# A change to a kernel

A Trainium2 kernel in raw Bass. Each change is traced through the code before it is run; then its result is given, and at the end why.

## The inputs

From the reference program:

~~~python
D_MODEL = 1024
BATCH = 1
SEQ = 2048
DEPTH = 1
CHUNK = 64
N_META = 16
HEAD_DIM = 64
N_Q_HEADS = 16
N_KV_HEADS = 2
Q_PER_KV = N_Q_HEADS // N_KV_HEADS
ATTN_WIDTH = N_Q_HEADS * HEAD_DIM
KV_WIDTH = N_KV_HEADS * HEAD_DIM
WINDOW = 128
WINDOW_CHUNKS = WINDOW // CHUNK
ROT_DIM = HEAD_DIM // 4
ROPE_THETA = 500000.0
POOL_WINDOWS = (2, 4, 8, 16)
N_POOL_GROUPS = len(POOL_WINDOWS)
POOL_WIDTH = D_MODEL
POOL_GROUP_DIM = POOL_WIDTH // N_POOL_GROUPS
MIX_WIDTH = ATTN_WIDTH + POOL_WIDTH
SPLIT_SIZES = (ATTN_WIDTH, KV_WIDTH, KV_WIDTH, ATTN_WIDTH, POOL_WIDTH, POOL_WIDTH)
IN_WIDTH = sum(SPLIT_SIZES)
SPLIT_POINTS = tuple(int(s) for s in np.cumsum(SPLIT_SIZES)[:-1])
EPS = 1e-6
NEG_INF = -1e30
kernel_name = "hymba_swa_sink_pool_hybrid"
_drawn_inputs = setup_inputs
def setup_inputs(seed: int = 0) -> dict:
    key = jax.random.key(seed)
    ks = jax.random.split(key, 9)
    f32 = jnp.float32
    x = jax.random.normal(ks[0], (BATCH, SEQ, D_MODEL), f32)
    meta_tokens = jax.random.normal(ks[1], (N_META, D_MODEL), f32)
    norm_gain = 1.0 + 0.02 * jax.random.normal(ks[2], (DEPTH, D_MODEL), f32)
    w_in = jax.random.normal(ks[3], (DEPTH, D_MODEL, IN_WIDTH), f32) * (D_MODEL ** -0.5)
    attn_sinks = jax.random.normal(ks[4], (DEPTH, N_Q_HEADS), f32)
    w_pool = jax.random.normal(ks[5], (DEPTH, N_POOL_GROUPS, POOL_GROUP_DIM, POOL_GROUP_DIM), f32) * (POOL_GROUP_DIM ** -0.5)
    pool_scale = 1.0 + 0.1 * jax.random.normal(ks[6], (DEPTH, POOL_WIDTH), f32)
    w_out = jax.random.normal(ks[7], (DEPTH, MIX_WIDTH, D_MODEL), f32) * (MIX_WIDTH ** -0.5)
    final_norm_gain = 1.0 + 0.02 * jax.random.normal(ks[8], (D_MODEL,), f32)
    return {"x": x, "meta_tokens": meta_tokens, "norm_gain": norm_gain, "w_in": w_in,
            "attn_sinks": attn_sinks, "w_pool": w_pool, "pool_scale": pool_scale,
            "w_out": w_out, "final_norm_gain": final_norm_gain}
def setup_inputs(seed=0):
    import zlib
    import numpy as np
    out = dict(_drawn_inputs(seed))
    spreads = {}
    factors = {'meta_tokens': 2.77, 'norm_gain': 5.472, 'attn_sinks': 8.0, 'final_norm_gain': 2.996}
    for name, (base, spread) in spreads.items():
        noise = np.random.default_rng([zlib.crc32(name.encode()), seed]).standard_normal(out[name].shape)
        drawn = base * np.exp(spread * noise) if base else spread * noise
        out[name] = jnp.asarray(drawn.astype(out[name].dtype))
    for name, factor in factors.items():
        out[name] = (out[name] * factor).astype(out[name].dtype)
    return out
~~~

## The kernel

This version passes the check below. Parts that the changes do not touch are left out, as marked.

~~~python
from contextlib import ExitStack
import numpy as np
import concourse.bass as bass
from concourse import mybir
F32 = mybir.dt.float32
F32R = mybir.dt.float32r
ACT = mybir.ActivationFunctionType
ALU = mybir.AluOpType
AXX = mybir.AxisListType.X
P = 128
D = 1024
KT = D // P
SEQ = 2048
META = 16
CH = 64
HD = 64
HALVES = 2
TOK = SEQ // HALVES
NTT = TOK // P
NCH = TOK // CH
TB = 512
NTB = TOK // TB
HT = 8
PT = 8
NG = 4
KEYS = META + 2 * CH
KPITCH = KEYS + META
META0 = 2 * CH
EPS = 1e-6
SOFTMAX_STEPS = 3
WARM = 20
# ... lines 32 to 38 stand in the diff
TPG = NTT // TG
# ... lines 40 to 47 stand in the diff
        arena = ctx.enter_context(nc.sbuf_tensor("arena", [P, (229344 - base - 64) // 4], F32))
        cursor = [base]
        def at(offset, name, shape, dt=F32):
            return nc.alloc_sbuf_tensor_at(name, shape, dt, offset=offset)
        def place(name, shape, dt=F32):
            size = 4 * int(np.prod(shape[1:]))
            offset = cursor[0]
            cursor[0] += (size + 31) // 32 * 32
            return at(offset, name, shape, dt), offset
        zh, zh_at = place("zh", [P, NTT, KT, P], F32R)
        zl, zl_at = place("zl", [P, NTT, KT, P], F32R)
        rows_in = [at(offset + 4 * TPG * D, name, [P, TPG, D]) for name, offset in (("rows0", zh_at), ("rows1", zl_at))]
# ... lines 60 to 72 stand in the diff
        swapped = at(pool_at + 12288, "swapped", [P, TOK])
        junk = at(pool_at + 12288, "junk", [P, D])
        r_at = cursor[0]
        pth, pth_at = place("pth", [P, 2, TB], F32R)
        ptl, _ = place("ptl", [P, 2, TB], F32R)
        probs = at(pth_at, "probs", [P, 4, 2 * KEYS])
        ptm, _ = place("ptm", [P, TB], F32R)
        qh, _ = place("qh", [P, HT * CH], F32R)
        ql, _ = place("ql", [P, HT * CH], F32R)
        kmask, _ = place("kmask", [P, 2, CH])
        km, _ = place("km", [P, META])
        kms, _ = place("kms", [P, META])
        kmm, _ = place("kmm", [P, 2, META])
        vm, _ = place("vm", [P, META])
        vmm, _ = place("vmm", [P, 2 * META])
        mprod, _ = place("mprod", [P, 2 * P])
        assert cursor[0] <= r_at + 4 * 4096
        xr = at(r_at, "xr", [P, 4, D])
        cursor[0] = r_at + 4 * 4096
        ubuf, u_at = place("ubuf", [P, PRE + TOK])
        rotsrc = at(u_at, "rotsrc", [P, TOK])
# ... lines 94 to 101 stand in the diff
        vl, _ = place("vl", [P, 4, HD], F32R)
        vmeta, _ = place("vmeta", [P, P], F32R)
        ident, _ = place("ident", [P, P])
        halo, _ = place("halo", [P, PT, META])
        zm, _ = place("zm", [P, KT, 2, META], F32R)
        cst, _ = place("cst", [P, 32])
        rotm, _ = place("rotm", [P, 2, META])
        stat, _ = place("stat", [P, 72])
        small, _ = place("small", [P, 16])
        assert cursor[0] <= 229344, cursor[0]
        sinks, pscale = cst[:, 10:18], cst[:, 18:26]
        wh, wl = wsplit[:, :, 0, :], wsplit[:, :, 1, :]
# ... lines 114 to 119 left out
        ps = ctx.enter_context(nc.psum_tensor("ps", [P, 8, TB], F32))
        OB, SPARE, PB = 4, 5, (6, 7)
        def sem(name):
            return ctx.enter_context(nc.semaphore(name))
# ... lines 124 to 128 left out
        rot_tab = sem("rot_tab")
# ... lines 130 to 136 left out
        z_ssq, z_std, z_rstd, z_norm, z_t, z_hi, z_lo = (sem("z_" + n) for n in ("ssq", "std", "rstd", "norm", "t", "hi", "lo"))
        w_hi, w_lo, c_used = sem("w_hi"), sem("w_lo"), sem("c_used")
        pb_done = [sem(f"pb_done{i}") for i in range(2)]
        pb_free = [sem(f"pb_free{i}") for i in range(2)]
        rot_in, rot_sw, rot_sin, rot_cos, rot_done = (sem("rot_" + n) for n in ("in", "sw", "sin", "cos", "done"))
        v_in, v_t, v_tok = sem("v_in"), sem("v_t"), sem("v_tok")
        vmm_r, vm_t, vm_hi, vm_done = sem("vmm_r"), sem("vm_t"), sem("vm_hi"), sem("vm_done")
        m_prod, m_sb, m_done, m_ev = sem("m_prod"), sem("m_sb"), sem("m_done"), sem("m_ev")
        km_sw, km_chain, km_done = sem("km_sw"), sem("km_chain"), sem("km_done")
        tanh_r = sem("tanh_r")
        s_done, s_mask, s_max, s_negm, s_sarg, s_exp = (sem("s_" + n) for n in ("done", "mask", "max", "negm", "sarg", "exp"))
        d_sum, d_rcp, p_ready, t_done = sem("d_sum"), sem("d_rcp"), sem("p_ready"), sem("t_done")
        pt_hi, pt_lo = sem("pt_hi"), sem("pt_lo")
# ... lines 150 to 162 stand in the diff
            return BLOCKS * h + A_TILES + GROUP_BLOCKS * g + r
        def block_c(h, tg, e):
            return BLOCKS * h + A_TILES + B_BLOCKS + C_STEPS * tg + e
        def use_a(h, a):
            return USES * h + a
        def use_b(h, g, r):
            return USES * h + A_TILES + GROUP_BLOCKS * g + r
        LAST_BLOCK = BLOCKS * HALVES - 1
# ... lines 171 to 178 stand in the diff
            elif not isinstance(pos, int) or pos > 2:
                eng.wait_ge(pb_done[1], USES * h + pos - 1)
            elif h > 0:
                slot_free_c(eng, h - 1, TG, pos)
        def slot_free_c(eng, h, tg, e):
            if not isinstance(e, int) or e >= 2:
                eng.wait_ge(c_used, (TG * h + tg) * (C_STEPS - 1) + e - 1)
            elif tg == 0:
                eng.wait_ge(pb_done[1], USES * (h + 1) + e - 1)
            elif e == 0:
# ... lines 189 to 197 stand in the diff
            def load(b, slot, src, size=1024, slot_first=False):
# ... lines 199 to 209 stand in the diff
                if h > 0:
                    for a in range(2):
                        load(block_a(h, a), a, wa[a])
# ... lines 213 to 223 stand in the diff
                            load(block_c(h, tg, 2 * i + slot), slot, wo[2 * i + slot])
            for t in range(TPG):
                sp.wait_ge(f_out, NTT * (HALVES - 1) + TPG + t + 1)
                sp.dma_start(out[HALVES - 1, TPG + t], rows[1][:, t, :]).then_inc(out_last, 16)
            sp.wait_ge(out_last, 16 * TPG)
        @block.gpsimd
        def _(pool):
            gp = nc.gpsimd
# ... lines 232 to 236 left out
            gp.memset(kl[:, :, :].bitcast(F32), 0.0).then_inc(s_done, CREDIT)
            gp.memset(vh[:, :, :].bitcast(F32), 0.0).then_inc(o_gate, CREDIT)
            gp.memset(vl[:, :, :].bitcast(F32), 0.0).then_inc(o_done, CREDIT)
            def load_tables(h):
                gp.dma_start(cos_t[:, :], rot[h, 0]).then_inc(rot_tab, 16)
                gp.dma_start(sin_t[:, :], rot[h, 1]).then_inc(rot_tab, 16)
            def store_rows(h, tg):
# ... lines 244 to 249 stand in the diff
                    gp.dma_start(xr[:, t - 4, :], x[h, t]).then_inc(x_in[t - 4], 16)
                if h == 0:
# ... lines 252 to 260 left out
                if h == 0:
# ... lines 262 to 277 left out
                    for kv in range(2):
                        last = gp.tensor_tensor(vmm[:, META * kv:META * kv + META], vm[:, :], cst[:, kv:kv + 1].to_broadcast([P, META]), ALU.mult)
# ... lines 280 to 286 left out
                with pool.Fori(0, NCH // 2) as pair:
                    for slot in range(2):
# ... lines 289 to 298 left out
                        gp.tensor_copy(kh[:, :, keys], kmask[:, :, :]).then_inc(ks_hi, 1)
                        settle(pool)
                        pool.wait_ge(qs_hi, n + 1)
                        gp.tensor_tensor(ql[:, :].rearrange("p (j t) -> p j t", t=CH), qk[:, c, 1:1 + HT, :],
                                         qh[:, :].bitcast(F32).rearrange("p (j t) -> p j t", t=CH), ALU.subtract).then_inc(qs_lo, 1)
# ... lines 304 to 310 stand in the diff
                pool.wait_ge(pb_done[1], USES * (h + 1))
                pool.wait_ge(o_done, NCH * (h + 1) + CREDIT)
# ... lines 313 to 318 stand in the diff
                        pool.wait_ge(c_used, (TG * h + tg) * (C_STEPS - 1) + 3 * t + 1)
                        gp.dma_start(rows_in[tg][:, t, :], x[h, TPG * tg + t]).then_inc(res_in, 16)
                        if tg == 0 and h + 1 < HALVES:
                            pool.wait_ge(c_used, (TG * h + tg) * (C_STEPS - 1) + 3 * t + 2)
                            gp.dma_start(xr[:, t, :], x[h + 1, t]).then_inc(x_in[t], 16)
# ... lines 324 to 331 left out
        def _(act):
            sc = nc.scalar
            def split_hi(h, pos, slot, size=1024):
                if isinstance(pos, tuple):
                    b = block_c(h, *pos)
                    slot_free_c(act, h, *pos)
                else:
                    b = BLOCKS * h + pos
                    slot_free(act, h, pos)
                act.wait_ge(w_in[slot], 8 * (b - slot + 2))
                sc.activation(wh[:, slot, 0:size], wraw[:, slot, 0:size], ACT.Copy).then_inc(w_hi, 1)
            def square(src, junk, acc):
                return sc.activation(junk, src, ACT.Square, scale=1.0 / 32.0, accum_out=acc)
            def z_head(h, t):
                if h == 0 and t < 4:
                    act.wait_ge(x_first[t], 16)
                else:
                    act.wait_ge(x_in[t % 4], 16 * (2 * h + t // 4))
                square(xr[:, t % 4, :], junk[:, :], ssq[:, t % 4:t % 4 + 1]).then_inc(z_ssq, 1)
                act.wait_ge(z_ssq, NTT * h + t + 1)
                sc.activation(std[:, t % 4:t % 4 + 1], ssq[:, t % 4:t % 4 + 1], ACT.Sqrt, bias=epst).then_inc(z_std, 1)
# ... lines 353 to 359 stand in the diff
                square(rows[t // TPG][:, t % TPG, :], spill, f_ss[:, t % 4:t % 4 + 1]).then_inc(f_ssq, 1)
                act.wait_ge(f_ssq, k + 1)
                sc.activation(f_sd[:, t % 4:t % 4 + 1], f_ss[:, t % 4:t % 4 + 1], ACT.Sqrt, bias=epst).then_inc(f_std, 1)
# ... lines 363 to 381 stand in the diff
                def to_rotary(h, a, r):
                    for tb in range(NTB):
                        act.wait_ge(pb_done[tb], use_a(h, a) + 1)
# ... lines 385 to 430 left out
                def tanh(use, tb):
                    act.wait_ge(pb_done[tb], use + 1)
                    sc.activation(wsum[:, tb * TB:tb * TB + TB], ps[:, PB[tb], :], ACT.Tanh, scale=0.5).then_inc(tanh_r, 1)
                with act.Fori(0, HT) as j:
                    split_hi(h, 3 + 2 * j, 1)
                    to_rotary(h, 2 + 2 * j, (1 + HT) * h + 1 + j)
                    split_hi(h, 4 + 2 * j, 0)
                    for tb in range(NTB):
                        tanh(use_a(h, 3 + 2 * j), tb)
# ... lines 440 to 446 stand in the diff
                                i = sc.activation(probs[:, u, kv * KEYS:kv * KEYS + KEYS], ps[:, u, kv * KEYS:kv * KEYS + KEYS], ACT.Exp,
                                                  bias=negm[:, 2 * u + kv:2 * u + kv + 1], scale=SCALE,
                                                  accum_out=den[:, 2 * u + kv:2 * u + kv + 1])
                            if u == 0:
                                act.wait_ge(s_sarg, n + 1)
# ... lines 452 to 461 stand in the diff
                                if tb == 0:
                                    act.wait_ge(u_halo, (1 + PT) * h + 1 + 2 * g + sub + h)
# ... lines 464 to 470 stand in the diff
                            copy_meta(2 + 2 * g + sub)
                        slot = sub % 2
                        lo_p, hi_p = slot * CH, slot * CH + CH
                        act.wait_ge(o_done, n + CREDIT)
                        sc.activation(vh[lo_p:hi_p, 0:4:3, :], vtok[lo_p:hi_p, 2 * g + sub // 2, :].rearrange("p (k d) -> p k d", k=2),
                                      ACT.Copy).then_inc(vw_hi, 1)
                        act.wait_ge(t_done, n + 1)
                        for kv in range(2):
                            sc.activation(pth[:, kv, :], ps[:, kv, :], ACT.Copy).then_inc(pt_hi, 1)
# ... lines 480 to 487 stand in the diff
                act.wait_ge(o_gate, NCH * h + NCH // TG + CREDIT)
                sc.activation(gsh[:, 0, :], gates[:, 0, 0:TB], ACT.Copy).then_inc(gs_hi, 1)
# ... lines 490 to 495 stand in the diff
                        split_hi(h, (tg, e + 1), 1 - slot)
                        gated_hi(tg, e + 1, 1 - slot)
# ... lines 498 to 516 left out
        def _(dve):
            ve = nc.vector
            def split_lo(b, slot, size=1024):
                dve.wait_ge(w_hi, b + 1)
                ve.tensor_tensor(wl[:, slot, 0:size], wraw[:, slot, 0:size], wh[:, slot, 0:size].bitcast(F32), ALU.subtract).then_inc(w_lo, 1)
# ... lines 522 to 526 left out
            def z_head(h, t):
                i = t % 4
                dve.wait_ge(z_std, NTT * h + t + 1)
                ve.reciprocal(rstd[:, i:i + 1], std[:, i:i + 1]).then_inc(z_rstd, 1)
                dve.wait_ge(z_rstd, NTT * h + t + 1)
                ve.scalar_tensor_tensor(xr[:, i, :], xr[:, i, :], rstd[:, i:i + 1], gainn[:, :], ALU.mult, ALU.mult).then_inc(z_norm, 1)
# ... lines 533 to 539 stand in the diff
                i = t % 4
                dve.wait_ge(f_std, k + 1)
                ve.reciprocal(f_rs[:, i:i + 1], f_sd[:, i:i + 1]).then_inc(f_rstd, 1)
                dve.wait_ge(f_rstd, k + 1)
                row = rows[t // TPG][:, t % TPG, :]
                gain = (gainf, gainf1)[t // TPG]
# ... lines 546 to 559 stand in the diff
                        z_tail(h, t)
                SWAP = [(i + 8) % 16 if i < 16 else i for i in range(32)]
# ... lines 562 to 595 left out
                if h == 0:
                    dve.wait_ge(zm_step, 6)
                    ve.tensor_tensor(zm[:, :, 1, :], ps[:, SPARE, 0:KT * META].rearrange("p (k t) -> p k t", t=META), zm[:, :, 0, :].bitcast(F32), ALU.subtract).then_inc(zm_step, 1)
                split_lo(block_a(h, 2), 0)
                dve.wait_ge(rot_tab, 32 * (h + 1))
                swap((1 + HT) * h)
                if h == 0:
# ... lines 603 to 608 stand in the diff
                else:
                    for t in range(TPG, NTT):
                        final_rows(h - 1, t)
                if h == 0:
                    dve.wait_ge(vm_hi, 1)
                    ve.tensor_tensor(vmeta[64:96, :], ps[0:32, SPARE, 0:P], vmeta[0:32, :].bitcast(F32), ALU.subtract).then_inc(vm_done, 1)
# ... lines 615 to 623 left out
                with dve.Fori(0, NG) as g:
                    for sub in range(4):
# ... lines 626 to 639 left out
                        if sub in (1, 2):
                            ut = PT * h + 2 * g + sub - 1
                            dve.wait_ge(u_in, 2 * ut + 2)
                            if h == 0:
                                dve.wait_ge(m_ev, 2 + ut + 1)
                            hold()
# ... lines 646 to 652 stand in the diff
                        if h > 0 and sub < 2:
                            dve.wait_ge(u_halo, 1 + PT + 1 + 2 * g + sub)
                            ve.tensor_copy(ubuf[:, PRE - META:PRE], halo[:, 2 * g + sub, :]).then_inc(u_halo, 1)
                        pr = probs[:, :, :].rearrange("p u (k s) -> p (u k) s", k=2)
                        for half in range(2):
                            heads = slice(4 * half, 4 * half + 4)
                            dve.wait_ge(s_exp, 2 * n + half + 1)
                            ve.tensor_tensor(dsum[:, heads], den[:, heads], esink[:, heads], ALU.add).then_inc(d_sum, 1)
                            dve.wait_ge(d_sum, 2 * n + half + 1)
# ... lines 662 to 671 stand in the diff
                                     (2 * HT + 2 * PT) * h + 2 * HT + 2 * (2 * g + sub - 2) + tb + 1, tb)
                        gate_tile(0)
# ... lines 674 to 676 left out
                        ve.tensor_tensor(vl[lo_p:hi_p, 0:4:3, :], vtok[lo_p:hi_p, 2 * g + sub // 2, :].rearrange("p (k d) -> p k d", k=2),
                                         vh[lo_p:hi_p, 0:4:3, :].bitcast(F32), ALU.subtract).then_inc(vw_lo, 1)
                        if h == 0 and sub < 2:
                            meta_sum(ubuf[:, PRE - META:PRE], 2 + 2 * g + sub)
                        for kv in range(2):
                            dve.wait_ge(pt_hi, 4 * n + kv + 1)
                            ve.tensor_tensor(ptl[:, kv, :], ps[:, kv, :], pth[:, kv, :].bitcast(F32), ALU.subtract)
                        dve.wait_ge(pt_hi, 4 * n + 4)
                        ve.tensor_tensor(ptm[32:64, :], ps[0:32, 2, :], ptm[0:32, :].bitcast(F32), ALU.subtract).then_inc(pt_lo, 1)
                        gate_tile(1)
# ... lines 687 to 700 stand in the diff
                    ve.tensor_tensor(gsl[:, slot, :], gates[:, e, tg * TB:tg * TB + TB], gsh[:, slot, :].bitcast(F32), ALU.subtract).then_inc(gs_lo, 1)
                def add_rows(tg, t):
# ... lines 703 to 735 left out
        def _(pe):
            te = nc.tensor
            def rhs_z(z, tb, k):
                return z[:, tb * (TB // P):(tb + 1) * (TB // P), k, :]
            def project_k0():
                pe.wait_ge(w_hi, block_a(h, 0) + 1)
                for pair in range(2):
                    cols = slice(2 * P * pair, 2 * P * (pair + 1))
# ... lines 744 to 750 left out
                for k in range(KT):
                    last = te.matmul(ps[:, 0, :], wh[:, 0, k * P:k * P + P], rhs_z(zl, 0, k), start=False, stop=k == KT - 1)
                last.then_inc(pb_done[0], 1)
            def project(slot, tb, k0, k1, bank=None):
                bank = tb if bank is None else bank
                for k in range(k0, k1):
# ... lines 757 to 759 left out
                    last = te.matmul(ps[:, PB[bank], :], w_l, rhs_z(zh, tb, k), start=False, stop=k == KT - 1)
# ... lines 761 to 763 left out
            def project_meta(slot):
                for k in range(KT):
                    last = te.matmul(ps[0:2 * META, SPARE, 0:2 * P], zm[:, k, :, :].rearrange("p l t -> p (l t)"),
                                     wsplit[:, slot, :, k * P:k * P + P], start=k == 0, stop=k == KT - 1)
                last.then_inc(m_prod, 1)
            def turn_meta(count):
                pe.wait_ge(m_sb, count + 1)
                for l in range(2):
                    last = te.matmul(ps[:, SPARE, 2 * P:2 * P + 2 * META], mprod[0:2 * META, l * P:l * P + P],
                                     ident[0:2 * META, 0:2 * META], start=l == 0, stop=l == 1)
# ... lines 774 to 797 stand in the diff
                    for tb in range(NTB):
                        bank_free(tb)
                        project(slot, tb, 0, KT)
                pe.wait_ge(z_lo, NTT * h + 1)
# ... lines 802 to 810 left out
                if h == 0:
                    pe.wait_ge(zm_step, 4)
                    for k in range(KT):
                        last = te.transpose(ps[:, SPARE, k * META:k * META + META], meta_rows[:, k * P:k * P + P], ident[0:META, 0:META])
# ... lines 815 to 834 left out
                for m in range(NTT):
                    last = te.transpose(ps[:, m // 4, (m % 4) * P:(m % 4) * P + P], wsum[:, m * P:m * P + P], ident[:, :])
# ... lines 837 to 850 left out
                with pe.Fori(0, NG) as g:
                    for sub in range(4):
# ... lines 853 to 855 left out
                        for u in range(4):
# ... lines 857 to 861 left out
                            last = te.matmul(so, q_l, k_h, start=False, stop=True)
                        last.then_inc(s_done, 1)
                        pe.wait_ge(w_lo, block_b(h, g, sub) + 1)
                        ut = PT * h + 2 * g + sub
                        def bank_free(tb):
# ... lines 867 to 873 stand in the diff
                            pe.wait_ge(m_ev, 2 + 2 * g + sub)
                            project_meta(slot)
# ... lines 876 to 882 left out
                        for u in range(4):
                            last = te.transpose(ps[0:32, 2, u * P:u * P + P], probs[:, u, META0:KPITCH], ident[:, :])
# ... lines 885 to 890 left out
                        pe.wait_ge(o_gate, n + CREDIT)
                        ob = ps[:, OB, :]
                        for kv in range(2):
                            v_h = vh[:, 2 * kv:2 * kv + 2, :].rearrange("p a d -> p (a d)")
                            v_l = vl[:, 2 * kv:2 * kv + 2, :].rearrange("p a d -> p (a d)")
                            te.matmul(ob, v_h, pth[:, kv, :], start=kv == 0, stop=False)
# ... lines 897 to 914 stand in the diff
                        if tg == 0 and first:
# ... lines 916 to 918 left out
                        for t in ts:
# ... lines 920 to 927 left out
                            for dh in range(2):
# ... lines 929 to 932 left out
                                last = te.matmul(co, g_l, w_h, start=False, stop=final)
# ... lines 934 to 945 left out
                    else:
# ... lines 947 to 953 stand in the diff
    ang = np.arange(META + SEQ, dtype=np.float32)[None, :] * inv[:, None]
    cos, sin = np.cos(ang).astype(np.float32), np.sin(ang).astype(np.float32)
    c = np.ones((HD, META + SEQ), np.float32)
    s = np.zeros((HD, META + SEQ), np.float32)
# ... lines 958 to 960 left out
def kernel(x, meta_tokens, norm_gain, w_in, attn_sinks, w_pool, pool_scale, w_out, final_norm_gain):
# ... lines 962 to 966 left out
    u0 = g0 + HT * P
    p0 = u0 + PT * P
    def tiles(cols):
        t = w[:, np.stack(cols)]
        return np.ascontiguousarray(t.reshape(KT, P, len(cols), P).transpose(2, 1, 0, 3).reshape(len(cols), P, KT * P))
    cols = [np.arange(k0, k0 + P), np.arange(v0, v0 + P)]
    for j in range(HT):
        cols += [q0 + pairs[j], g0 + pairs[j]]
# ... lines 975 to 984 stand in the diff
    consts[:HD, 0] = 1.0
    consts[HD:, 1] = 1.0
    consts[:, 2:6] = [0.5, 0.25, 0.125, 0.0625]
# ... lines 988 to 995 left out
    rot = np.stack([np.stack([t[:, META + h * TOK:META + (h + 1) * TOK] for t in (cos, sin)]) for h in range(HALVES)])
    rot_meta = np.stack([cos[:, :META], sin[:, :META]], axis=1)
# ... lines 998 to 1004 stand in the diff
    }
# ... lines 1006 to 1015 left out
~~~

## The check

Each version is built for the chip and then run in the instruction-level simulator with its race detector on. The run must end, and the outputs must be finite and agree with the reference within bounds. A version can fail by a data race, a semaphore race, a deadlock, NaN or inf, wrong values, a read of memory that it has not written, or a refusal by the build. The simulator fills memory that was never written with NaN and refuses most reads of bytes that still belong to an earlier tile. The race detector takes semaphore waits and drains, with what follows from them, as order. Queue order serves between TensorE's matmuls and transposes, except in the row-tile case below; on another engine it does not order a compute instruction's write after an earlier compute instruction's read, whatever the distance. It also counts as data races, when nothing orders them, two engines on one PSUM bank and 32-partition quadrant, reads included; two matmuls from different row tiles of one tiling mode into one bank and quadrant; and two Pool instructions in which different Q7 cores both read or both write the same 16 partitions, the cores being counted from each operand's start partition. A wait on an engine's compute instruction covers its earlier compute instructions. Most reads of SBUF or PSUM bytes last written under another tensor's name are refused, padding included.

## Change 1, to the kernel above

~~~diff
--- before.py
+++ after.py
@@ -32,7 +32,7 @@
 SCALE = HD ** -0.5
 PRE = 32
 A_TILES = 2 + 2 * HT
-GROUP_BLOCKS = 6
+GROUP_BLOCKS = 4
 B_BLOCKS = NG * GROUP_BLOCKS
 C_STEPS = HT + PT
 TG = 2
@@ -40,8 +40,9 @@
 C_BLOCKS = TG * C_STEPS
 BLOCKS = A_TILES + B_BLOCKS + C_BLOCKS
 USES = A_TILES + B_BLOCKS
-FREES = HT + 4 * NG
-def build(nc, x, meta, wa, wb, wp, wo, gain_n, gain_f, consts, ident_d, rot, rot_meta, out):
+FREES = HT + 2 * NG
+def build(nc, x, meta, wa, wu, wb, wp, wo, gain_n, gain_f, consts, ident_d, rot, rot_meta, out):
+    wc = nc.dram_tensor("wc", (NG, 2, P, KT * P), F32, kind="Internal").ap()
     ctx = ExitStack()
     with ctx:
         base = 16512
@@ -60,13 +61,18 @@
         gates, g_at = place("gates", [P, HT, TOK])
         rows = [rows_in[0], at(g_at, "rows1_out", [P, TPG, D])]
         gainf1 = at(g_at + 4 * TOK * (HT - 1), "gainf1", [P, D])
+        cu_at = g_at + 4 * D
+        cuh = at(cu_at, "cuh", [P, 4, D], F32R)
+        cul = at(cu_at + 16 * D, "cul", [P, 4, D], F32R)
+        curaw = at(cu_at + 32 * D, "curaw", [P, 4, D])
+        cout = at(cu_at + 48 * D, "cout", [P, 2, 2, D])
         meta_rows = at(g_at, "meta_rows", [META, D])
         qk, qk_at = place("qk", [P, NCH, 1 + HT, CH])
         gates = at(g_at, "gates_all", [P, HT + PT, TOK])
         wraw, _ = place("wraw", [P, 2, 1024])
         wsplit, _ = place("wsplit", [P, 2, 2, 1024], F32R)
-        plh, pool_at = place("plh", [P, 2, TOK], F32R)
-        pll, _ = place("pll", [P, 2, TOK], F32R)
+        pooled, pool_at = place("pooled", [P, 2, TOK])
+        cursor[0] = pool_at + 16 * TOK
         cos_t = at(pool_at, "cos_t", [P, TOK])
         sin_t = at(pool_at + 4096, "sin_t", [P, TOK])
         gainn = at(pool_at + 8192, "gainn", [P, D])
@@ -94,8 +100,11 @@
         gsh = at(u_at, "gsh", [P, 2, TB], F32R)
         wsum, wsum_at = place("wsum", [P, META + TOK])
         gsl = at(wsum_at, "gsl", [P, 2, TB], F32R)
+        cph = at(u_at, "cph", [P, 2, 2 * 2 * P], F32R)
+        cpl = at(wsum_at, "cpl", [P, 2, 2 * 2 * P], F32R)
         vtok, vtok_at = place("vtok", [P, NTT, P])
         gainf = at(vtok_at, "gainf", [P, D])
+        cpraw = at(vtok_at, "cpraw", [P, 2, 2 * 2 * P])
         kh, _ = place("kh", [P, 2, KPITCH], F32R)
         kl, _ = place("kl", [P, 2, KPITCH], F32R)
         vh, _ = place("vh", [P, 4, HD], F32R)
@@ -150,13 +159,19 @@
         o_done, o_gate = sem("o_done"), sem("o_gate")
         qs_hi, qs_lo, ks_m, ks_hi, qs_ready = sem("qs_hi"), sem("qs_lo"), sem("ks_m"), sem("ks_hi"), sem("qs_ready")
         vw_hi, vw_lo = sem("vw_hi"), sem("vw_lo")
-        u_in, u_sum, u_pool, u_hi, u_lo, u_halo = (sem("u_" + n) for n in ("in", "sum", "pool", "hi", "lo", "halo"))
+        u_in, u_sum, u_pool, u_halo = (sem("u_" + n) for n in ("in", "sum", "pool", "halo"))
         gs_hi, gs_lo, gs_first = sem("gs_hi"), sem("gs_lo"), sem("gs_first")
         c_done, h_add = sem("c_done"), sem("h_add")
         f_ssq, f_std, f_rstd, f_out = sem("f_ssq"), sem("f_std"), sem("f_rstd"), sem("f_out")
         zero_r = sem("zero_r")
         eps_r = sem("eps_r")
         psc_r = sem("psc_r")
+        cu_in = [sem(f"cu_in{i}") for i in range(4)]
+        cp_in = [sem(f"cp_in{i}") for i in range(2)]
+        cu_hi, cu_lo, cp_hi, cp_lo = sem("cu_hi"), sem("cu_lo"), sem("cp_hi"), sem("cp_lo")
+        cm_done, cm_sb = sem("cm_done"), sem("cm_sb")
+        wc_out = [sem(f"wc_out{i}") for i in range(2)]
+        p_gate = sem("p_gate")
         def block_a(h, a):
             return BLOCKS * h + a
         def block_b(h, g, r):
@@ -171,8 +186,13 @@
         CREDIT = 1
         def settle(eng):
             eng.wait_ge(const_in, 32)
-        def z_bank(t):
+        def z_bank(h, t):
+            if h == 0 and t < 4:
+                return 4 + 2 * (t % 2)
             return PB[0] if t == 3 else 2 * (t % 3)
+        def composed(eng):
+            for parity in range(2):
+                eng.wait_ge(wc_out[parity], 16 * 2 * NG // 2)
         def slot_free(eng, h, pos):
             if isinstance(pos, int) and pos == 2:
                 eng.wait_ge(pb_done[0], USES * h + 2)
@@ -189,9 +209,6 @@
                 eng.wait_ge(c_used, (TG * h + tg) * (C_STEPS - 1))
             else:
                 eng.wait_ge(c_done, (TG * h + tg) * TPG)
-        SMALL = 256
-        def size_b(r):
-            return SMALL if r >= 4 else 1024
         block = ctx.enter_context(nc.Block())
         @block.sync
         def _(sp):
@@ -199,11 +216,24 @@
                 if not slot_first:
                     sp.wait_ge(w_lo, b - 1)
                 sp.dma_start(wraw[:, slot, 0:size], src).then_inc(w_in[slot], 16)
+            def load_pool(g):
+                if g >= 2:
+                    sp.wait_ge(cp_lo, g - 1)
+                sp.dma_start(cpraw[:, g % 2, :], wp[g]).then_inc(cp_in[g % 2], 16)
+                for ct in range(2):
+                    i = 2 * g + ct
+                    if i >= 4:
+                        sp.wait_ge(cu_lo, i - 3)
+                    sp.dma_start(curaw[:, i % 4, :], wu[g, ct]).then_inc(cu_in[i % 4], 16)
+            load_pool(0)
             sp.dma_start(xr[:, 0, :], x[0, 0]).then_inc(x_first[0], 16)
             sp.dma_start(xr[:, 1, :], x[0, 1]).then_inc(x_first[1], 16)
             sp.dma_start(gainn[:, :], gain_n).then_inc(gn_first, 16)
+            load_pool(1)
             for t in range(2, 4):
                 sp.dma_start(xr[:, t, :], x[0, t]).then_inc(x_first[t], 16)
+            load_pool(2)
+            load_pool(3)
             load(0, 0, wa[0], slot_first=True)
             load(1, 1, wa[1], slot_first=True)
             for h in range(HALVES):
@@ -213,11 +243,13 @@
                 with sp.Fori(1, A_TILES // 2) as i:
                     for slot in range(2):
                         load(block_a(h, 2 * i + slot), slot, wa[2 * i + slot])
+                if h == 0:
+                    composed(sp)
                 with sp.Fori(0, NG) as g:
-                    for r in range(4):
-                        load(block_b(h, g, r), r % 2, wb[g, r])
                     for r in range(2):
-                        load(block_b(h, g, 4 + r), r, wp[g, r], SMALL)
+                        load(block_b(h, g, r), r, wc[g, r])
+                    for r in range(2):
+                        load(block_b(h, g, 2 + r), r, wb[g, r])
                 for tg in range(TG):
                     with sp.Fori(0, C_STEPS // 2) as i:
                         for slot in range(2):
@@ -244,6 +276,10 @@
                 with pool.Fori(0, TPG) as t:
                     pool.wait_ge(f_out, NTT * h + TPG * tg + t + 1)
                     gp.dma_start(out[h, TPG * tg + t], rows[tg][:, t, :]).then_inc(out_done[tg], 16)
+            for g in range(NG):
+                pool.wait_ge(cm_sb, 2 * g + 2)
+                for dt in range(2):
+                    gp.dma_start(wc[g, dt], cout[:, g % 2, dt, :]).then_inc(wc_out[g % 2], 16)
             for h in range(HALVES):
                 for t in range(4, NTT):
                     pool.wait_ge(z_t, NTT * h + t - 4 + 1)
@@ -304,7 +340,7 @@
                         settle(pool)
                         pool.wait_ge(ks_hi, n + 1)
                         gp.tensor_tensor(kl[:, :, keys], kmask[:, :, :], kh[:, :, keys].bitcast(F32), ALU.subtract).then_inc(qs_ready, 1)
-                pool.wait_ge(pb_free[1], FREES * (h + 1) - 2 + CREDIT)
+                pool.wait_ge(pb_free[0], FREES * (h + 1) + CREDIT)
                 pool.wait_ge(gs_hi, C_BLOCKS * h + 1)
                 gp.tensor_tensor(gsl[:, 0, :], gates[:, 0, 0:TB], gsh[:, 0, :].bitcast(F32), ALU.subtract).then_inc(gs_first, 1)
                 pool.wait_ge(vw_lo, NCH * (h + 1))
@@ -313,6 +349,7 @@
                 gp.dma_start(gainf[:, :], gain_f).then_inc(gf_in, 16)
                 if h + 1 < HALVES:
                     gp.dma_start(gainn[:, :], gain_n).then_inc(gn_in, 16)
+                    pool.wait_ge(p_gate, PT * (h + 1))
                     load_tables(h + 1)
                 for tg in range(TG):
                     for t in range(TPG):
@@ -353,7 +390,7 @@
             def z_tail(h, t):
                 act.wait_ge(z_t, NTT * h + t + 1)
                 sc.activation(zh[:, t, :, :].rearrange("p k t -> p (k t)"),
-                              ps[:, z_bank(t):z_bank(t) + 2, :].rearrange("p b n -> p (b n)"), ACT.Copy).then_inc(z_hi, 1)
+                              ps[:, z_bank(h, t):z_bank(h, t) + 2, :].rearrange("p b n -> p (b n)"), ACT.Copy).then_inc(z_hi, 1)
             def final_stats(h, t, spill=junk[:, :]):
                 k = NTT * h + t
                 act.wait_ge(h_add, k + 1)
@@ -363,19 +400,42 @@
             def copy_meta(count):
                 act.wait_ge(m_prod, count + 1)
                 sc.activation(mprod[0:2 * META, :], ps[0:2 * META, SPARE, 0:2 * P], ACT.Copy).then_inc(m_sb, 1)
+            def turned_hi(g):
+                for ct in range(2):
+                    i = 2 * g + ct
+                    if i >= 4:
+                        act.wait_ge(cm_done, 2 * (g - 1))
+                    act.wait_ge(cu_in[i % 4], 16 * (i // 4 + 1))
+                    sc.activation(cuh[:, i % 4, :], curaw[:, i % 4, :], ACT.Copy).then_inc(cu_hi, 1)
+            def copy_product(g):
+                if g >= 2:
+                    act.wait_ge(wc_out[g % 2], 16 * 2 * (g // 2))
+                for part in range(2):
+                    act.wait_ge(cm_done, 2 * g + part + 1)
+                    sc.activation(cout[:, g % 2, :, part * TB:part * TB + TB].rearrange("p d (k c) -> p k d c", c=P),
+                                  ps[:, 2 * part:2 * part + 2, :].rearrange("p b (j d c) -> p (b j) d c", d=2, c=P),
+                                  ACT.Copy).then_inc(cm_sb, 1)
             for h in range(HALVES):
                 if h == 0:
                     act.wait_ge(eps_r, 1)
                     sc.activation(f_sd[:, 3:4], epst, ACT.Sqrt)
+                    turned_hi(0)
                     z_head(0, 0)
                     z_head(0, 1)
+                    turned_hi(1)
+                    z_tail(0, 0)
+                    z_tail(0, 1)
+                    copy_product(0)
                     z_head(0, 2)
-                    z_tail(0, 0)
                     z_head(0, 3)
-                    z_tail(0, 1)
-                    split_hi(0, 0, 0)
+                    turned_hi(2)
+                    copy_product(1)
                     z_tail(0, 2)
                     z_tail(0, 3)
+                    turned_hi(3)
+                    copy_product(2)
+                    split_hi(0, 0, 0)
+                    copy_product(3)
                 else:
                     for t in range(4):
                         z_tail(h, t)
@@ -440,7 +500,7 @@
                 with act.Fori(0, NG) as g:
                     for sub in range(4):
                         n = NCH * h + 4 * g + sub
-                        split_hi(h, A_TILES + GROUP_BLOCKS * g + sub + 1, (sub + 1) % 2, size_b(sub + 1))
+                        split_hi(h, A_TILES + GROUP_BLOCKS * g + sub + 1, (sub + 1) % 2)
                         act.wait_ge(s_negm, n + 1)
                         for u in range(4):
                             for kv in range(2):
@@ -452,10 +512,6 @@
                                 sc.activation(esink, sarg, ACT.Exp)
                             elif u % 2 == 1:
                                 i.then_inc(s_exp, 1)
-                        if sub in (1, 2):
-                            ut = PT * h + 2 * g + sub - 1
-                            act.wait_ge(u_pool, ut + 1)
-                            sc.activation(plh[:, sub - 1, :], wsum[:, META:META + TOK], ACT.Copy).then_inc(u_hi, 1)
                         def copy_out(tb):
                             if sub < 2:
                                 act.wait_ge(pb_done[tb], use_b(h, g, sub) + 1)
@@ -464,7 +520,7 @@
                                 sc.activation(ubuf[:, PRE + tb * TB:PRE + tb * TB + TB], ps[:, PB[tb], :], ACT.Copy).then_inc(u_in, 1)
                             else:
                                 if sub == 2 and tb == 0:
-                                    act.wait_ge(u_lo, PT * h + 2 * g + 2)
+                                    act.wait_ge(u_pool, PT * h + 2 * g + 2)
                                 tanh(use_b(h, g, sub), tb)
                         copy_out(0)
                         if h == 0 and sub < 2:
@@ -480,8 +536,6 @@
                         sc.activation(ptm[0:32, :], ps[0:32, 2, :], ACT.Copy).then_inc(pt_hi, 1)
                         sc.activation(ptm[64:96, :], ps[0:32, 2, :], ACT.Copy).then_inc(pt_hi, 1)
                         copy_out(1)
-                    split_hi(h, A_TILES + GROUP_BLOCKS * g + 5, 1, SMALL)
-                    split_hi(h, A_TILES + GROUP_BLOCKS * g + 6, 0)
                 def gated_hi(tg, e, slot):
                     slot_free_c(act, h, tg, e)
                     sc.activation(gsh[:, slot, :], gates[:, e, tg * TB:tg * TB + TB], ACT.Copy).then_inc(gs_hi, 1)
@@ -490,6 +544,7 @@
                 act.wait_ge(o_gate, NCH * (h + 1) + CREDIT)
                 act.wait_ge(pb_free[0], FREES * (h + 1) + CREDIT)
                 act.wait_ge(pb_free[1], FREES * (h + 1) + CREDIT)
+                act.wait_ge(p_gate, PT * (h + 1))
                 for tg in range(TG):
                     last_group = h + 1 == HALVES and tg + 1 == TG
                     def step(e, slot):
@@ -533,7 +588,7 @@
             def z_tail(h, t):
                 dve.wait_ge(z_hi, NTT * h + t + 1)
                 ve.tensor_tensor(zl[:, t, :, :].rearrange("p k t -> p (k t)"),
-                                 ps[:, z_bank(t):z_bank(t) + 2, :].rearrange("p b n -> p (b n)"),
+                                 ps[:, z_bank(h, t):z_bank(h, t) + 2, :].rearrange("p b n -> p (b n)"),
                                  zh[:, t, :, :].rearrange("p k t -> p (k t)").bitcast(F32), ALU.subtract).then_inc(z_lo, 1)
             def final_rows(h, t):
                 k = NTT * h + t
@@ -546,14 +601,36 @@
                 if t == TPG:
                     dve.wait_ge(gf_in, 32 * (h + 1))
                 ve.scalar_tensor_tensor(row, row, f_rs[:, i:i + 1], gain[:, :], ALU.mult, ALU.mult).then_inc(f_out, 1)
+            def map_split(g):
+                if g >= 2:
+                    dve.wait_ge(cm_done, 2 * (g - 1))
+                dve.wait_ge(cp_in[g % 2], 16 * (g // 2 + 1))
+                ve.tensor_copy(cph[:, g % 2, :], cpraw[:, g % 2, :]).then_inc(cp_hi, 1)
+                dve.wait_ge(cp_hi, g + 1)
+                ve.tensor_tensor(cpl[:, g % 2, :], cpraw[:, g % 2, :], cph[:, g % 2, :].bitcast(F32), ALU.subtract).then_inc(cp_lo, 1)
+            def turned_lo(g):
+                for ct in range(2):
+                    i = 2 * g + ct
+                    dve.wait_ge(cu_hi, i + 1)
+                    ve.tensor_tensor(cul[:, i % 4, :], curaw[:, i % 4, :], cuh[:, i % 4, :].bitcast(F32), ALU.subtract).then_inc(cu_lo, 1)
+            map_split(0)
+            turned_lo(0)
             dve.wait_ge(gn_first, 16)
-            for t in range(4):
-                z_head(0, t)
+            z_head(0, 0)
+            z_head(0, 1)
+            map_split(1)
+            turned_lo(1)
             z_tail(0, 0)
             z_tail(0, 1)
-            split_lo(0, 0)
+            z_head(0, 2)
+            z_head(0, 3)
+            map_split(2)
+            turned_lo(2)
             z_tail(0, 2)
             z_tail(0, 3)
+            map_split(3)
+            turned_lo(3)
+            split_lo(0, 0)
             for h in range(HALVES):
                 if h > 0:
                     for t in range(4):
@@ -603,6 +680,8 @@
                     meta_sum(km[:, :], 0)
                     dve.wait_ge(m_ev, 1)
                     ve.stream_shuffle(kms[:, :], km[:, :], SWAP).then_inc(km_sw, 1)
+                if h == 0:
+                    composed(dve)
                 rotate((1 + HT) * h, qk[:, :, 0, :])
                 if h == 0:
                     meta_sum(vm[:, :], 1)
@@ -646,7 +725,9 @@
                             ve.tensor_tensor_scan(wsum[:, :], ubuf[:, META:PRE + TOK], ubuf[:, bass.ds(META - (2 << g), META + TOK)], 0.0,
                                                   ALU.add, ALU.subtract).then_inc(u_sum, 1)
                             dve.wait_ge(u_sum, ut + 1)
-                            ve.scalar_tensor_tensor(wsum[:, META:META + TOK], wsum[:, META:META + TOK], cst[:, bass.ds(2 + g, 1)],
+                            if sub == 1:
+                                dve.wait_ge(p_gate, PT * h + 2 * g)
+                            ve.scalar_tensor_tensor(pooled[:, sub - 1, :], wsum[:, META:META + TOK], cst[:, bass.ds(2 + g, 1)],
                                                     ubuf[:, PRE:PRE + TOK], ALU.mult, ALU.subtract).then_inc(u_pool, 1)
                             if h == 0:
                                 ve.tensor_copy(halo[:, 2 * g + sub - 1, :], ubuf[:, TOK + PRE - META:TOK + PRE]).then_inc(u_halo, 1)
@@ -662,10 +743,7 @@
                             ve.reciprocal(rden[:, heads], dsum[:, heads]).then_inc(d_rcp, 1)
                             dve.wait_ge(d_rcp, 2 * n + half + 1)
                             ve.tensor_tensor(pr[:, heads], pr[:, heads], rden[:, heads].unsqueeze(2).to_broadcast([P, 4, KEYS]), ALU.mult).then_inc(p_ready, 1)
-                        if sub in (1, 2):
-                            dve.wait_ge(u_hi, ut + 1)
-                            ve.tensor_tensor(pll[:, sub - 1, :], wsum[:, META:META + TOK], plh[:, sub - 1, :].bitcast(F32), ALU.subtract).then_inc(u_lo, 1)
-                        split_lo(block_b(h, g, sub + 1), (sub + 1) % 2, size_b(sub + 1))
+                        split_lo(block_b(h, g, sub + 1), (sub + 1) % 2)
                         def gate_tile(tb):
                             if sub >= 2:
                                 silu(gates[:, HT + 2 * g + sub - 2, tb * TB:tb * TB + TB], None,
@@ -687,14 +765,12 @@
                         dve.wait_ge(o_done, n + 1 + CREDIT)
                         gslice = gates[:, 0:HT, bass.ds((4 * g + sub) * CH, CH)]
                         ve.scalar_tensor_tensor(gslice, ps[:, OB, :].rearrange("p (j t) -> p j t", t=CH), 0.5, gslice, ALU.mult, ALU.mult).then_inc(o_gate, 1)
-                    split_lo(block_b(h, g, 5), 1, SMALL)
-                    for dt in range(2):
-                        if dt == 1:
-                            split_lo(block_b(h, g, 6), 0)
-                        for tb in range(NTB):
-                            dve.wait_ge(pb_done[tb], use_b(h, g, 4 + dt) + 1)
-                            gt = gates[:, HT + 2 * g + dt, tb * TB:tb * TB + TB]
-                            ve.scalar_tensor_tensor(gt, ps[:, PB[tb], :], stat[:, bass.ds(56 + 2 * g + dt, 1)], gt, ALU.mult, ALU.mult).then_inc(pb_free[tb], 1)
+                        if sub >= 2:
+                            i = 2 * g + sub - 2
+                            for tb in range(NTB):
+                                dve.wait_ge(pb_free[tb], FREES * h + HT + i + 1 + CREDIT)
+                            ve.scalar_tensor_tensor(gates[:, HT + i, :], pooled[:, sub - 2, :], stat[:, bass.ds(56 + i, 1)],
+                                                    gates[:, HT + i, :], ALU.mult, ALU.mult).then_inc(p_gate, 1)
                 def gated_lo(tg, e, slot):
                     b = C_BLOCKS * h + C_STEPS * tg + e
                     dve.wait_ge(gs_hi, b + 1)
@@ -774,24 +850,55 @@
                 last.then_inc(m_done, 1)
             def z_transpose(h, t):
                 pe.wait_ge(z_norm, NTT * h + t + 1)
-                if t == 6:
+                if h == 0 and t in (2, 3):
+                    pe.wait_ge(z_lo, t - 1)
+                elif t == 6:
                     pe.wait_ge(rot_in, 2 * (1 + HT) * h + 1)
                 elif t > 3:
                     pe.wait_ge(z_lo, NTT * h + t - 2)
+                    if h == 0:
+                        pe.wait_ge(cm_sb, 2 * NG)
                 elif h > 0:
                     pe.wait_ge(h_add, NTT * h - TPG + t + 1)
                 for k in range(KT):
-                    last = te.transpose(ps[:, z_bank(t) + k // 4, (k % 4) * P:(k % 4) * P + P], xr[:, t % 4, k * P:k * P + P], ident[:, :])
+                    last = te.transpose(ps[:, z_bank(h, t) + k // 4, (k % 4) * P:(k % 4) * P + P], xr[:, t % 4, k * P:k * P + P], ident[:, :])
                 last.then_inc(z_t, 1)
             pe.wait_ge(zero_r, 1)
             with pe.Fori(0, WARM // 4):
                 for _ in range(4):
                     te.matmul(ps[:, SPARE, 0:2 * KEYS], kh[:, 0, 0:P], kh[:, :, :].rearrange("p k s -> p (k s)")[:, 0:2 * KEYS], start=True, stop=True)
             pe.wait_ge(ident_in, 16)
+            def product(g):
+                pe.wait_ge(cp_lo, g + 1)
+                for part in range(2):
+                    if g > 0:
+                        pe.wait_ge(cm_sb, 2 * (g - 1) + part + 1)
+                    for ct in range(2):
+                        i = 2 * g + ct
+                        if part == 0:
+                            pe.wait_ge(cu_lo, i + 1)
+                        m_h, m_l = (w[:, g % 2, ct * 2 * P:(ct + 1) * 2 * P] for w in (cph, cpl))
+                        for k in range(4 * part, 4 * part + 4):
+                            u_h, u_l = (w[:, i % 4, k * P:k * P + P] for w in (cuh, cul))
+                            po = ps[:, k // 2, k % 2 * 2 * P:(k % 2 + 1) * 2 * P]
+                            te.matmul(po, u_h, m_h, start=ct == 0 and k % 2 == 0, stop=False)
+                            te.matmul(po, u_h, m_l, start=False, stop=False)
+                            last = te.matmul(po, u_l, m_h, start=False, stop=ct == 1 and k % 2 == 1)
+                    last.then_inc(cm_done, 1)
             for h in range(HALVES):
-                for t in range(4):
-                    z_transpose(h, t)
-                if h > 0:
+                if h == 0:
+                    product(0)
+                    z_transpose(0, 0)
+                    z_transpose(0, 1)
+                    product(1)
+                    z_transpose(0, 2)
+                    z_transpose(0, 3)
+                    product(2)
+                    product(3)
+                    pe.wait_ge(cm_sb, 2 * NG - 1)
+                else:
+                    for t in range(4):
+                        z_transpose(h, t)
                     pe.wait_ge(h_add, NTT * h)
                 def tile_a(a, slot, bank_free):
                     pe.wait_ge(w_lo, block_a(h, a) + 1)
@@ -867,7 +974,7 @@
                             if sub in (1, 2):
                                 pe.wait_ge(u_in, 2 * (ut - 1) + tb + 1)
                             else:
-                                pe.wait_ge(pb_free[tb], FREES * h + HT + 4 * g + sub // 3 + CREDIT)
+                                pe.wait_ge(pb_free[tb], FREES * h + HT + 2 * g + sub // 3 + CREDIT)
                         bank_free(0)
                         project(slot, 0, 0, KT)
                         if h == 0 and sub < 2:
@@ -897,18 +1004,6 @@
                             te.matmul(ob, v_h, ptl[:, kv, :], start=False, stop=False)
                             te.matmul(ob, v_l, pth[:, kv, :], start=False, stop=False)
                         te.matmul(ob, vmeta[0:96, :], ptm[0:96, :], start=False, stop=True).then_inc(o_done, 1)
-                    for dt in range(2):
-                        pe.wait_ge(w_lo, block_b(h, g, 4 + dt) + 1)
-                        pe.wait_ge(u_lo, PT * h + 2 * g + 2)
-                        for tb in range(NTB):
-                            pe.wait_ge(pb_free[tb], FREES * h + HT + 4 * g + 2 + dt + CREDIT)
-                            mo = ps[:, PB[tb], :]
-                            for ct in range(2):
-                                m_h, m_l = wh[:, dt, ct * P:ct * P + P], wl[:, dt, ct * P:ct * P + P]
-                                te.matmul(mo, m_h, plh[:, ct, tb * TB:tb * TB + TB], start=ct == 0, stop=False)
-                                te.matmul(mo, m_h, pll[:, ct, tb * TB:tb * TB + TB], start=False, stop=False)
-                                last = te.matmul(mo, m_l, plh[:, ct, tb * TB:tb * TB + TB], start=False, stop=ct == 1)
-                            last.then_inc(pb_done[tb], 1)
                 for tg in range(TG):
                     def step(e, slot, first=False, final=False, ts=range(TPG)):
                         pe.wait_ge(w_lo, block_c(h, tg, e) + 1)
@@ -947,7 +1042,7 @@
                         for ts in ([0, 1], [2], [3]):
                             step(C_STEPS - 2, 0, ts=ts)
                             step(C_STEPS - 1, 1, final=True, ts=ts)
-_INS = ["x", "meta", "wa", "wb", "wp", "wo", "gain_n", "gain_f", "consts", "ident", "rot", "rot_meta"]
+_INS = ["x", "meta", "wa", "wu", "wb", "wp", "wo", "gain_n", "gain_f", "consts", "ident", "rot", "rot_meta"]
 def rotary_tables():
     half = HD // 4 // 2
     inv = (np.float32(500000.0) ** (-np.arange(half, dtype=np.float32) * np.float32(2.0 / (HD // 4)))).astype(np.float32)
@@ -975,10 +1070,10 @@
     wa = tiles(cols)
     cols = []
     for g in range(NG):
-        for first in (u0, p0):
-            cols += [np.arange(first + (2 * g + i) * P, first + (2 * g + i + 1) * P) for i in range(2)]
-    wb = tiles(cols).reshape(NG, 4, P, KT * P)
-    wp = np.ascontiguousarray(np.asarray(w_pool)[0].reshape(NG, 2, P, 2, P).transpose(0, 3, 2, 1, 4).reshape(NG, 2, P, 2 * P))
+        cols += [np.arange(p0 + (2 * g + i) * P, p0 + (2 * g + i + 1) * P) for i in range(2)]
+    wb = tiles(cols).reshape(NG, 2, P, KT * P)
+    wu = np.ascontiguousarray(w[:, u0:p0].T.reshape(NG, 2, P, D))
+    wp = np.ascontiguousarray(np.asarray(w_pool)[0].reshape(NG, 2, P, 2 * P).transpose(0, 2, 1, 3).reshape(NG, P, 4 * P))
     rows = np.concatenate(pairs + [HT * P + np.arange(PT * P)])
     wo = np.ascontiguousarray(np.asarray(w_out)[0][rows].reshape(C_STEPS, P, D))
     consts = np.zeros((P, 32), np.float32)
@@ -998,7 +1093,7 @@
     arrays = {
         "x": np.asarray(x)[0].reshape(HALVES, NTT, P, D),
         "meta": np.asarray(meta_tokens),
-        "wa": wa, "wb": wb, "wp": wp, "wo": wo,
+        "wa": wa, "wu": wu, "wb": wb, "wp": wp, "wo": wo,
         "gain_n": np.broadcast_to(np.asarray(norm_gain)[0], (P, D)),
         "gain_f": np.broadcast_to(np.asarray(final_norm_gain), (P, D)),
         "consts": consts, "ident": np.eye(P, dtype=np.float32), "rot": rot, "rot_meta": rot_meta,
~~~

### Trace

1. Hunks in order.
 - Constants: GROUP_BLOCKS 6→4, FREES HT+4NG → HT+2NG; DRAM tensor `wc`.
 - Places: `cuh`, `cul`, `curaw`, `cout` over gates/qk; `pooled` replaces `plh`/`pll`; `cph` over ubuf, `cpl` over wsum, `cpraw` over vtok.
 - Semaphores: u_hi/u_lo go; cu_*, cp_*, cm_*, wc_out, p_gate come. `z_bank(h, t)`; `composed`.
 - SP: `load_pool`, B loads of wc then wb. Pool: wc stores, changed pb_free wait, p_gate before tables.
 - ACT and DVE: split and copy helpers, new prologue order, B without plh/pll, p_gate multiply.
 - PE: `product`, new z waits, mixing matmuls removed. Host: wu, wb, wp layouts.

2. Space. gates is 32768 B and qk is 16·9·64·4 = 36864 B, 69632 in all. cuh sits at 4096..20480, cul ..36864, curaw ..53248, cout ..69632, ending exactly at wraw. cph is 4096 B in ubuf's 4224, cpl 4096 in 4160, cpraw 4096 in 4096. pooled is 8192 and the cursor advances 16384, as plh plus pll did. The total is unchanged.

3. Meaning. Pooling is linear in time with one window per group g, and the map stays inside the group, so the map may move before pooling. `wu[g, ct]` has partition c and free D. In `te.matmul(po, u_h, m_h…)` the output partition is the input row within tile k, and the free index is the 256 outputs. `wp[g]` is [c, ct, 256], matching `ct * 2 * P`. cout receives "p k d c", giving cout[dt][k*128+c], the layout of `tiles`. The ps view merges (b j) with strides 512 and 256, which is legal; both sides are [P,4,2,128]. Meta tokens use the same composed block through project_meta, so the history agrees.

4. PSUM flags in product. Bank k//2 holds two k. Does the second k lose its sum? `start=ct == 0 and k % 2 == 0` clears the bank once. The Trainium skill's PSUM page says a matmul without first_mm overwrites where the bit is clear, so k odd starts by overwriting. ct=1 starts nothing and adds. Closed.

5. Product banks. Part 0 uses banks 0,1, part 1 uses 2,3; cm_done goes up by 2 per g. product(1) part 0 waits cm_sb≥1, part 1 ≥2; product(3) waits 5, 6. ACT reads part p only after cm_done 2g+p+1. No bank is shared in time.

6. z banks in h=0: t=0..3 take 4, 6, 4, 6. t=2 waits z_lo≥1, t=3 waits ≥2; z_lo follows z_hi, so both readers are done. t=4 uses 2,3 and waits z_lo≥2 and cm_sb≥8. t=5 uses 4,5 and waits z_lo≥3, which is t=2. t=6 uses 0,1, after rot_in and after cm_sb≥7. t=7 uses 2,3 with z_lo≥5. project_k0 writes bank 0 after cm_sb≥7, where g=3 part 0 is copied.

7. Staging buffers. curaw i=4 waits cu_lo≥1, which follows cu_hi≥1; i=7 waits 4. cpraw g=2 waits cp_lo≥1. cuh i=4 waits cm_done≥2, i=6 waits ≥4. cul i=4 follows cu_hi≥5, hence that same wait. cph g=2 waits cm_done≥2. cout g=2 waits wc_out[0]≥32, exactly two stores; the next store cannot increment until cm_sb 6, after that wait, so the value is unambiguous.

8. Prologue deadlock? PE: product0, zt0, zt1, product1, zt2, zt3, product2, product3. ACT's copy_product(0) follows z_tail 0,1, whose z_t PE issues before product1's cm_sb wait. DVE's map_split(1) and turned_lo(1) need cu_hi 3,4, issued by ACT before its tails. DVE z_head(0,2) needs z_std 3, after copy_product(0), which needs only product0. turned_hi(3) needs cm_done≥4 and cu_lo≥4, both earlier. split_hi(0,0,0) needs the SP load behind load_pool(3), which waits cp_lo≥2 and cu_lo≥4. Pool needs only cm_sb. No cycle.

9. wc in DRAM. Parity stores are 2 groups × 2 × 16 = 64; `composed` waits 64 on both, so SP reads landed bytes. For cout under qk, DVE calls composed before the first rotate into qk. PE reads of cuh, cul, cph, cpl precede its first pb_done, on which ACT's copy_k waits before rotsrc.

10. Weight slots. BLOCKS = 18+16+32 = 66, even. In B, pos 18+4g+sub+1 has slot (sub+1)%2. For pos 34 slot_free waits pb_done[1]≥33, the use of pos 32. sub=3 splits the next group's r=0 or C block 0, so the removed fifth and sixth splits leave no gap. USES = 34 matches four projections per group.

11. pb_free. A gives 8 per tb, B two per group. Sub 0 waits HT+2g, sub 3 HT+2g+1, with the credit; both match. silu's body is left out, so its increment is taken as before. Pool's gsl[0] covers wsum 0..511, which silu tb 0 reads; pb_free[0] at FREES(h+1)+credit names that read. gsl[1] follows ACT's wait on pb_free[1].

12. pooled. Is its write over cos_t and sin_t ordered after DVE's own reads? `dve.wait_ge(u_sum, ut+1)` waits on the scan, covering earlier DVE work. At g=1, p_gate≥2 closes reuse; in h=1 it is ≥8. Sub 1's result is read at the end of sub 2, with d_sum waits between. The gate product waits pb_free[tb] at HT+i+1+credit, so silu is complete. wsum at sub 2: ACT's tanh waits u_pool 2g+2, after the read. ubuf's overwrite waits u_halo, issued after the pooling op.

13. Removed PE mixing: pb_done[1] at USES(h+1) now comes before the last attention matmul. Does Pool's xr load overwrite pth early? `pool.wait_ge(o_done, NCH * (h + 1) + CREDIT)` stands and covers it. Tables for h+1 wait p_gate 8(h+1); ACT waits for it before gating the pool tiles. Most of PE's first C waits are left out.

14. Weighing: no printed line gives a fault. The riskiest access is the qk write over cout while Pool's DMAs may still read it, closed by `composed(dve)`; next is xr over pth, closed by o_done. The forecast is a pass, with residual risk in unprinted waits.

Verdict before the run: it passes the check (chance of passing: 83 in 100).

### Result

The version passed the check. It also gave the right result on a Trainium2 chip.

## Why change 1 passed

A near version failed with a data race:

~~~text
RaceCondition: Single-core race (core 0)
WRITE(sin_t_67) without proper synchronization with prior op READ(pooled_65) which is DVE instruction #444, but this WRITE is only synchronized with DVE instructions through #441. The current op is SDMA packets on SWDGE queue 0 (qPoolDynamic) engines 0,1,2,3,4,5,6,7,8,9,10,11,12,13,14,15 (#21 on engine 0).
[cut]
~~~

From that version to this one:

~~~diff
--- before.py
+++ after.py
@@ -350,4 +350,5 @@
                 if h + 1 < HALVES:
                     gp.dma_start(gainn[:, :], gain_n).then_inc(gn_in, 16)
+                    pool.wait_ge(p_gate, PT * (h + 1))
                     load_tables(h + 1)
                 for tg in range(TG):
~~~

The change moves pooling after the composed projection. `pooled` therefore lies at `pool_at` for 8192 bytes, under `cos_t` and `sin_t` (`pool_at + 4096`). Its last reader is no longer PE: it is DVE's closing multiply `scalar_tensor_tensor(gates[:, HT + i, :], pooled[:, sub - 2, :], …)`, which increments `p_gate`. Pool reloads those bytes through `load_tables(h + 1)`.

The other waits ahead of that reload name `pb_free[0]`, `gs_hi`, `vw_lo`, `pb_done[1]` and `o_done`. None follows the last multiply: DVE issues it after its own `o_done` wait and the `o_gate` operation. The line that closes the gap is `pool.wait_ge(p_gate, PT * (h + 1))`, which reaches 8 in the first half only when all eight multiplies are done.

The near version lacked only that line. Its message names the pair: WRITE(sin_t_67) on the Pool DMA queue against READ(pooled_65) by DVE #444, with order only through #441. The half `pooled[:, 1, :]` is exactly the 4096 bytes under `sin_t`.

In the kernel before the change, PE's mixing matmuls read `plh` and `pll`, and their `pb_done[1]` count, which Pool waited for at `USES * (h + 1)`, protected the reload. The deciding rule comes from the code and message: a wait orders only what its increments follow.

The trace in hindsight. The forecast was right. Step 13 decided it with "Tables for h+1 wait p_gate 8(h+1)", and step 12 placed `pooled` over `cos_t`. Neither states the pair `sin_t` against `pooled[:, 1, :]`, and step 14 ranks the qk write over cout as riskiest, so the real risk is closed only in passing. Step 11 took silu's increments from a left-out body, step 13 left PE's first C waits open and placed the last `pb_done[1]` before attention work whose surrounding lines are partly omitted. The pass settles those for the simulator; the stated chip result was right as well.

To carry over. When a buffer's last reader moves to another engine, check every later overwrite of the same bytes under an aliased name, and confirm that a semaphore it waits on is incremented by the new last reader or by something that follows it.
